# A change to a kernel

A Trainium2 kernel in Tile. Each change is traced through the code before it is run; then its result is given, and at the end why.

## The inputs

From the reference program:

~~~python
D_MODEL = 1024
BATCH = 1
SEQ = 512
DEPTH = 1
D_MIX = D_MODEL
N_MIXERS = 4
GROUP_W = D_MIX // N_MIXERS
HEAD_DIM = 64
N_HEADS_G = GROUP_W // HEAD_DIM
SSD_STATE = 128
SSD_CONV = 4
SSD_CHUNK = 128
RWKV_DECAY_LORA = 32
RWKV_A_LORA = 32
RWKV_GATE_LORA = 64
RWKV_GN_EPS = 64e-5
GLA_DK = GROUP_W // 2
GLA_HEAD_K = GLA_DK // N_HEADS_G
GLA_GATE_LORA = 16
GLA_GATE_TAU = 16.0
GLA_CHUNK = 64
MLSTM_CONV = 4
MLSTM_CHUNK = 64
N_EXPERTS = 32
TOP_K = 4
D_EXPERT = D_MODEL
SWIGLU_LIMIT = 7.0
SWIGLU_ALPHA = 1.702
EXPERT_BLOCK = 128
PLE_DIM = 256
DEEPNORM_ALPHA = (2 * DEPTH) ** 0.25
DEEPNORM_BETA = (8 * DEPTH) ** -0.25
LN_EPS = 1e-5
NORM_EPS = 1e-5
SSD_SPLITS = (GROUP_W, GROUP_W, SSD_STATE, SSD_STATE, N_HEADS_G)
RWKV_SPLITS = (GROUP_W, GROUP_W, GROUP_W, RWKV_DECAY_LORA, RWKV_A_LORA, RWKV_GATE_LORA)
GLA_SPLITS = (GLA_DK, GLA_DK, GROUP_W, GLA_GATE_LORA, GROUP_W)
MLSTM_SPLITS = (GROUP_W, GROUP_W, GROUP_W, N_HEADS_G, N_HEADS_G, GROUP_W)
~~~

The reference program's inputs, by name, type and shape:

~~~text
x: float32 [1, 512, 1024]
p: float32 [1, 1, 512, 256]
w_in: float32 [1, 1024, 3484]
w_out: float32 [1, 1024, 1024]
ln1_g: float32 [1, 1024]
ln1_b: float32 [1, 1024]
ssd_conv_w: float32 [1, 4, 512]
ssd_conv_b: float32 [1, 512]
ssd_a_log: float32 [1, 4]
ssd_dt_bias: float32 [1, 4]
ssd_d: float32 [1, 4]
ssd_norm_g: float32 [1, 256]
rwkv_mu: float32 [1, 896]
rwkv_w0: float32 [1, 256]
rwkv_w_up: float32 [1, 32, 256]
rwkv_a0: float32 [1, 256]
rwkv_a_up: float32 [1, 32, 256]
rwkv_g_up: float32 [1, 64, 256]
rwkv_k_k: float32 [1, 256]
rwkv_k_a: float32 [1, 256]
rwkv_r_k: float32 [1, 4, 64]
rwkv_ln_g: float32 [1, 256]
rwkv_ln_b: float32 [1, 256]
gla_gate_up: float32 [1, 16, 128]
gla_gate_b: float32 [1, 128]
gla_norm_g: float32 [1, 256]
mlstm_conv_w: float32 [1, 4, 512]
mlstm_conv_b: float32 [1, 512]
mlstm_i_b: float32 [1, 4]
mlstm_f_b: float32 [1, 4]
mlstm_norm_g: float32 [1, 256]
router_w: float32 [1, 1024, 32]
router_b: float32 [1, 32]
exp_w_gu: float32 [1, 32, 1024, 2048]
exp_b_gu: float32 [1, 32, 2048]
exp_w_down: float32 [1, 32, 1024, 1024]
exp_b_down: float32 [1, 32, 1024]
ple_gate_w: float32 [1, 1024, 1024]
ple_proj: float32 [1, 256, 1024]
ln2_g: float32 [1, 1024]
ln2_b: float32 [1, 1024]
~~~

## The kernel

This version passes the check below. Parts that the changes do not touch are left out, as marked.

~~~python
import math
from contextlib import ExitStack
import concourse.bass as bass
import concourse.tile as tile
from concourse import mybir
from concourse._compat import with_exitstack
F32 = mybir.dt.float32
F32R = mybir.dt.float32r
BF = mybir.dt.bfloat16
I32 = mybir.dt.int32
U32 = mybir.dt.uint32
AF = mybir.ActivationFunctionType
ALU = mybir.AluOpType
PSUM = bass.MemoryType.PSUM
DRAM = bass.MemoryType.DRAM
ALPHA = 2.0 ** 0.25
T = 512
D = 1024
E = 32
NT = 4
KT = 8
C0 = math.exp(-0.5)
SLOTS = {"rb": 14, "xh": 8, "wr": 2, "wh": 2, "wl": 2, "zb": 4, "zc": 7, "yy": 2, "rc": 4, "rd": 6, "mc": 5, "md": 4}
BANKS = {"r": 2, "o": 1, "p": 2, "m": 3}
RING2 = 8
RING3, XG, AB = 8, 2, 2
CAP = 96
NS = CAP // 32
OPT = {"conv": ("sx0",), "lnt": ("vv","va","aa","va"), "lov": ("zb",), "pl": (0,5,8,13,16,21), "pt": (), "em": 20, "wk": 6, "ml": 0, "hold": 0, "gm": (0,), "pe": 0, "order": "SABZDIgvLqmoM", "wm": (10,8,0), "bn": (), "ad": (), "rb": (2,0,3), "pf": {(0,1):15}, "ex": 4, "xq": 1, "aq": 1,  "ap": 2, "t1": (8,8), "pa": 1,  "op": ((2,1),(0,))}
EMPTY = 4096.0
BLOCKS = ["lora", "rk0", "rk1", "rr0", "rr1", "rv0", "rv1", "small", "sx0", "sx1", "sB", "sC",
          "mq0", "mq1", "mk0", "mk1", "gq", "gk"]
BI = {n: i for i, n in enumerate(BLOCKS)}
GROUPS = ["sz", "go", "mv", "gv", "mo"]
GI = {n: i for i, n in enumerate(GROUPS)}
PV = {}
def _pv(name, n):
    PV[name] = (sum(w for _, w in PV.values()), n)
# ... lines 39 to 41 left out
NPV = sum(w for _, w in PV.values())
@with_exitstack
def tile_hybrid_trunk(ctx: ExitStack, tc: tile.TileContext, A, out, dbg=None):
    nc = tc.nc
    v, s, g, pe, sy = nc.vector, nc.scalar, nc.gpsimd, nc.tensor, nc.sync
    const = ctx.enter_context(tc.tile_pool(name="const", bufs=1))
    dram = ctx.enter_context(tc.tile_pool(name="dram", bufs=1, space=DRAM))
    ident = const.tile([128, 128], F32, name="ident")
# ... lines 50 to 52 left out
    ones = const.tile([128, 128], F32, name="ones")
    v.memset(ones, 1.0)
    tri = const.tile([128, 128], F32, name="tri")
    g.affine_select(out=tri, in_=ones, compare_op=ALU.is_ge, fill=0.0, base=0,
                    pattern=[[1, 128]], channel_multiplier=-1)
    x1d = dram.tile([T, D], F32, name="x1d")
    accd = dram.tile([T, D], F32, name="accd")
    ovt = dram.tile([128, E + 2], F32, name="ovt")
    ove = dram.tile([128, 1], I32, name="ove")
    R = {
        "rankm": const.tile([128, NT, E], F32, name="rankm"),
        "aux": const.tile([128, NT, E, 5], BF, name="aux"),
        "cnt": const.tile([128, E], F32, name="cnt"),
        "biasd": dram.tile([96, 3 * D], BF, name="biasd"),
        "sel": const.tile([96, E], BF, name="sel"),
        "iota": const.tile([128, 128], BF, name="iota"), "iota3": const.tile([128, NS, 4, 32], BF, name="iota3"),
        "row": const.tile([128, 1], F32, name="row"), "auxi": const.tile([128, NT, 2], BF, name="auxi"), "mx": const.tile([128, NT, 8], F32, name="mx"), "oh": const.tile([128, NT, 4, E], BF, name="oh"),
    }
    rbp = ctx.enter_context(tc.tile_pool(name="rbp", bufs=1, side="right"))
# ... lines 72 to 76 left out
def _rsqrt(nc, pool, y, x, scale, eps, name):
    v = nc.vector
    z, a = pool.tile(y.shape, F32, name=name + "z"), pool.tile(y.shape, F32, name=name + "a")
# ... lines 80 to 95 left out
def mixers(tc, nc, A, rbp, dram, mix, ctx, ident, ones, tri, x1d, accd, R, dbg):
    v, s, g, pe, sy = nc.vector, nc.scalar, nc.gpsimd, nc.tensor, nc.sync
    mp = mix.enter_context(tc.tile_pool(name="mp", bufs=1))
    wk = mix.enter_context(tc.tile_pool(name="wk", bufs=1))
    wq = mix.enter_context(tc.tile_pool(name="wq", bufs=1))
    early = ExitStack()
    wrp = ctx.enter_context(tc.tile_pool(name="wrp", bufs=1, side="right"))
    wz = early.enter_context(tc.tile_pool(name="wz", bufs=1, side="right"))
    pg = mix.enter_context(tc.tile_pool(name="pg", bufs=1, space=PSUM))
    def tl(tag, shape, name, dtype=F32):
        return {"rb": rbp, "zb": wz, "zc": wz, "rd": wz, "wr": wrp, "yy": wq, "rc": wq, "mc": wq}.get(tag, wk).tile(shape, dtype, name=name, tag=tag, bufs=SLOTS[tag])
    def ps(tag, name):
        return pg.tile([128, 512], F32, name=name, tag=tag, bufs=BANKS[tag])
    def mm(o, l, r, start=True, stop=True, **kw):
        pe.matmul(o, l, r, start=start, stop=stop, **kw)
    def flat(t):
        return t.rearrange("p a b -> p (a b)")
    W2 = [128, 2, 512]
    def split(src, shape, name, hi="wh", lo="wl", raw="wr"):
        w = tl(raw, shape, name)
        sy.dma_start(w, src)
        wh, wl = tl(hi, shape, name + "h", F32R), tl(lo, shape, name + "l", F32R)
        s.activation(wh, w, AF.Copy)
        (v if (raw if raw == "zb" else name[:2]) in OPT["lov"] else g).tensor_sub(wl, w, wh.bitcast(F32))
        return wh, wl
    def wsplit(i):
        return split(A["wA"][i], [128, KT, 128], "w")
    def warm(n):
        p = ps("m", "warm")
        for _ in range(n):
            mm(p, wt[:, 0:128], wt)
    wt = mp.tile([128, 512], BF, name="wt")
# ... lines 128 to 132 left out
    pv = mp.tile([128, NPV], F32, name="pv")
    tv = mp.tile([128, 16], F32, name="tv")
    up = mp.tile([128, 256], F32, name="up")
    gup = mp.tile([128, 128], F32, name="gup")
    gv = mp.tile([128, 4, 256], F32, name="gv")
    for t_, n in ((pv, "pv"), (tv, "tv"), (up, "up")):
        nc.scalar.dma_start(t_, A[n])
    nc.scalar.dma_start(gup[96:112], A["gup"])
    nc.scalar.dma_start(flat(gv), A["gv"].to_broadcast([128, 1024]))
    def P(name, i=0, t=pv):
        o, n = PV[name]
        assert i < n
        return t[:, o + i:o + i + 1]
    omu = mp.tile([128, 7], F32, name="omu")
    v.tensor_scalar(omu, pv[:, 0:7], -1.0, 1.0, op0=ALU.mult, op1=ALU.add)
    pvh = mp.tile([128, NPV], F32, name="pvh")
    v.tensor_scalar(pvh, pv, 0.5, None, op0=ALU.mult)
    H = lambda name, i=0: P(name, i, pvh)
    kb = mp.tile([128, 2], F32, name="kb")
# ... lines 152 to 160 left out
    m64 = mp.tile([128, 2, 64], F32, name="m64")
    g.memset(m64, 1.0)
    for q in range(2):
        r = slice(64 * q, 64 * q + 64)
        for i in range(2):
            g.affine_select(out=m64[r, i], in_=m64[r, i], compare_op=ALU.is_ge, fill=0.0, base=-i,
                            pattern=[[1, 64]], channel_multiplier=-1)
    mbd = mp.tile([128, 128], F32, name="mbd")
    g.tensor_copy(mbd, tri)
    g.memset(mbd[0:64, 64:128], 0.0)
    def proj(name):
        i = BI[name]
        wh, wl = w0 if i == 0 else wsplit(i)
        p = ps("p", "pj")
        n = 0
        for a, b in ((wh, xh), (wl, xh), (wh, xl)):
            for k in range(KT):
                if i == 0 and n in (2, 4, 6):
                    warm(OPT["wm"][1])
                mm(p, a[:, k], b[k // 2][:, k % 2], start=(n == 0), stop=(n == 3 * KT - 1))
                n += 1
        return p
    def projt(name):
        i = GI[name]
        w = [split(A["wT"][i, h], [128, 4, 256], "w") for h in range(2)]
        for c in range(NT):
            tk = slice(128 * c, 128 * c + 128)
            p = ps("p", "pt")
            n = 0
            for a, b in ((0, xh), (1, xh), (0, xl)):
                for k in range(KT):
                    mm(p[:, 0:256], b[k // 2][:, k % 2, tk], w[k // 4][a][:, k % 4], start=(n == 0), stop=(n == 3 * KT - 1))
                    n += 1
            yield p[:, 0:256]
    Y = {}
    def finish_tm(name, k, i, y, tag, pt="m"):
        if k // 2 not in Y:
            Y[k // 2] = (tl(tag, W2, name + "h", F32R), tl(tag, W2, name + "l", F32R))
        yh, yl = Y[k // 2]
        tk = slice(128 * i, 128 * i + 128)
        p = ps(pt, "yT")
        for j in range(2):
            pe.transpose(p[:, 128 * j:128 * j + 128], y[:, 128 * j:128 * j + 128], ident)
        pp_ = p[:, 0:256].rearrange("p (j t) -> p j t", j=2)
        s.activation(yh[:, :, tk], pp_, AF.Copy)
        R["done"] = v.tensor_sub(yl[:, :, tk], pp_, yh[:, :, tk].bitcast(F32)).ins
        if dbg is not None and name in dbg:
            sy.dma_start(dbg[name][128 * i:128 * i + 128], y)
    def rsqrt(y, x, scale, eps, name):
        _rsqrt(nc, mp, y, x, scale, eps, name)
    def shift_mix(p, i, dst):
        s.activation(dst, p, AF.Copy, scale=omu[:, i:i + 1])
        v.scalar_tensor_tensor(dst[:, 1:], p[:, :511], P("mu", i), dst[:, 1:], op0=ALU.mult, op1=ALU.add)
    HP = [(j, p, slice(64 * p, 64 * p + 64)) for j in range(2) for p in range(2)]
    def rwkv():
# ... lines 216 to 221 left out
        for j in range(2):
            c = slice(128 * j, 128 * j + 128)
            p = ps("r", "zw")
            mm(p, up[0:32, c], lo[0:32])
            s.activation(sgw[:, j], p, AF.Tanh, scale=0.5, bias=H("w0", j))
            p = ps("r", "za")
            mm(p, up[32:64, c], lo[32:64])
            s.activation(aa[:, j], p, AF.Tanh, scale=0.5, bias=H("a0", j))
            p = ps("r", "zg")
            mm(p, up[64:128, c], lo[64:128])
            s.activation(gg[:, j], p, AF.Copy)
        rk_ = tl("rb", W2, "rk")
        for j in range(2):
# ... lines 235 to 239 left out
        cs = tl("zb", W2, "cs")
        v.tensor_tensor_scan(flat(cs), flat(ris), flat(sgw), 0.0, op0=ALU.mult, op1=ALU.add)
        v.tensor_sub(sgw, cs, sgw)
        ep, em, eex = tl("rb", W2, "ep"), tl("rb", W2, "em"), sgw
        s.activation(ep, cs, AF.Exp, scale=-C0 / 2)
        s.activation(em, cs, AF.Exp, scale=C0 / 2)
        s.activation(eex, sgw, AF.Exp, scale=-C0 / 2)
# ... lines 247 to 253 left out
        s.activation(rn, rn, AF.Exp, scale=-0.5, bias=kb[:, 0:1])
# ... lines 255 to 260 left out
        AR = [tl("rb", [128, 8, 2, 64], f"AR{j}") for j in range(2)]
        KB = [tl("rb", [128, 8, 2, 64], f"KB{j}") for j in range(2)]
# ... lines 263 to 267 left out
        pend = mp.tile([128, 2, 8, 1], F32, name="pend")
# ... lines 269 to 272 left out
        G = [tl("rb", [128, 2, 4, 2, 64], f"G{i}") for i in range(NT)]
        gd = dram.tile([2, NT, 2, 4, 32, 32], F32, name="gd")
# ... lines 275 to 314 left out
        td = [dram.tile([2, 2, 32, 512], F32, name=f"td{n}") for n in range(2)]
        for t_, src in zip(td, (Tx, Tn)):
            sy.dma_start(t_.rearrange("q d b n -> (q d b) n"), flat(src))
        AQ = tl("rb", [128, 32, 32], "AQ")
# ... lines 319 to 338 left out
        SS = mp.tile([128, 2, 2, 2, 64], F32, name="SS", tag="SS")
        g.memset(SS, 0.0)
        SP = mp.tile([128, 2, 64], F32, name="SP")
        def turned(c):
            tk = slice(64 * c, 64 * c + 64)
            KT_, VU = tl("rd", [128, 256], "KT"), tl("rd", [128, 4, 64], "VU")
            p_ = ps("o", "kT")
            for j in range(2):
                pe.transpose(p_[:, 128 * j:128 * j + 128], KB[j][:, c].rearrange("p a b -> p (a b)"), ident)
                pe.transpose(p_[0:64, 256 + 128 * j:384 + 128 * j], rv_[:, j, tk], ident)
            s.activation(KT_, p_[:, 0:256], AF.Copy)
            s.activation(VU[0:64].rearrange("p a b -> p (a b)"), p_[0:64, 256:512], AF.Copy)
            return KT_, VU
        ahead = turned(0)
        for c in range(8):
            i, cc = c // 2, c % 2
            S0, S1 = SS[:, c % 2], SS[:, (c + 1) % 2]
            KT_, VU = ahead
            if c < 7:
                ahead = turned(c + 1)
            W = tl("rd", [128, 4, 64], "W")
# ... lines 360 to 392 left out
            mu = mp.tile([128, 3, 4], F32, name=f"rmu{i}")
# ... lines 394 to 432 left out
    Z = {}
    q8 = lambda n: mp.tile([128, NT, 8], F32, name=n)
    q4 = lambda n: mp.tile([128, NT, 4], F32, name=n)
    def bc4(ap):
        return ap[:, None].to_broadcast([128, NT, 4])
    def group(name, fn, tag="zb"):
        t_ = Z[name] = tl(tag, [128, NT, 256], "z_" + name)
        for i, p in enumerate(projt(name)):
            if fn == "value":
                s.activation(t_[:, i], p, AF.Copy)
            else:
                s.activation(t_[:, i], p, AF.Tanh, scale=0.5)
            if fn == "silu":
                v.scalar_tensor_tensor(t_[:, i], t_[:, i], 1.0, p, op0=ALU.add, op1=ALU.mult)
    def small():
# ... lines 448 to 451 left out
        for i in range(NT):
            pe.transpose(p[:, 128 * i:128 * i + 128], sm[:, 128 * i:128 * i + 128], ident)
        v.tensor_copy(flat(smt), p)
        sx_, se, z1, z2, po = q8("spx"), q8("spe"), q8("spz"), q8("spz2"), q8("spp")
        v.tensor_tensor(sx_[:, :, 0:4], smt[:, :, 0:4], bc4(tv[:, 0:4]), op=ALU.add)
        v.scalar_tensor_tensor(sx_[:, :, 4:8], smt[:, :, 64:68], -1.0, bc4(tv[:, 8:12]), op0=ALU.mult, op1=ALU.subtract)
        ipre = q4("ipre")
        v.tensor_tensor(ipre, smt[:, :, 32:36], bc4(tv[:, 12:16]), op=ALU.add)
        v.scalar_tensor_tensor(se, sx_, -1.0, sx_, op0=ALU.mult, op1=ALU.min)
        s.activation(se, se, AF.Exp)
        v.tensor_scalar(z1, se, 2.0, None, op0=ALU.add)
        v.reciprocal(z1, z1)
# ... lines 464 to 471 left out
        Z["sp"], Z["ipre"] = sx_, ipre
        ris64 = tl("mc", [128, 512], "ris64")
        g.memset(ris64, 1.0)
        g.memset(ris64.rearrange("p (c t) -> p c t", t=64)[:, :, 0:1], 0.0)
        p = ps("m", "gz")
        mm(p, gup[96:112], sm[96:112])
        la, ge, eq = (tl("zc", [128, 512], n) for n in ("la", "ge", "eq"))
        s.activation(ge, p, AF.Abs, bias=P("ggb"))
        s.activation(ge, ge, AF.Exp, scale=-1.0)
        s.activation(ge, ge, AF.Ln, bias=kb[:, 1:2])
        v.tensor_scalar(la, p, P("ggb"), 0.0, op0=ALU.add, op1=ALU.min)
        v.tensor_sub(la, la, ge)
        v.tensor_tensor_scan(ge, ris64, la, 0.0, op0=ALU.mult, op1=ALU.add)
        s.activation(eq, ge, AF.Exp, scale=1.0 / 16)
        s.activation(ge, ge, AF.Exp, scale=-1.0 / 16)
        Z["la"], Z["ge"], Z["eq"] = la, ge, eq
    def wide(src, name, tag="mc"):
        t = tl(tag, [128, NT, 4, 32], name)
        g.memset(t, 0.0)
        v.tensor_copy(t[:, :, :, 0], src)
        return t.rearrange("p i h c -> p i (h c)")
    def rows_of(src, name, pt, tag):
        w = wide(src, name + "w", tag)
        p = ps(pt, name)
        for c in range(NT):
            pe.transpose(p[:, 128 * c:128 * c + 128], w[:, c], ident)
        return p
    def cols_of(rows, name, pt):
        p = ps(pt, name)
        for c in range(NT):
            pe.transpose(p[:, 128 * c:128 * c + 128], rows[:, 128 * c:128 * c + 128], ident)
        return p.rearrange("p (i h c) -> p i h c", i=NT, h=4)[:, :, :, 0]
    h64_ = lambda t: t.rearrange("p (h d) -> p h d", d=64)
    def ssd():
        sp = Z["sp"]
        xs, Bf, Cf = Z["xs"], Z["Bf"], Z["Cf"]
        sA, adt = mp.tile([128, 4], F32, name="sA"), q4("adt")
        s.activation(sA, tv[:, 4:8], AF.Exp)
        v.scalar_tensor_tensor(adt, sp[:, :, 0:4], -1.0, bc4(sA), op0=ALU.mult, op1=ALU.mult)
        p = ps("m", "acum")
        mm(p[:, 0:16], tri, flat(adt))
        mm(p[:, 16:32], ones, flat(adt))
        ac = mp.tile([128, 2, NT, 4], F32, name="ac")
        v.tensor_copy(ac.rearrange("p i a b -> p (i a b)"), p[:, 0:32])
        nac, dst_, etot, eac = q4("nac"), q4("dst"), q4("etot"), q4("eac")
        v.tensor_scalar(nac, ac[:, 0], -1.0, None, op0=ALU.mult)
        v.tensor_sub(dst_, ac[:, 1], ac[:, 0])
        s.activation(dst_, dst_, AF.Exp)
        s.activation(etot, ac[:, 1], AF.Exp)
        s.activation(eac, ac[:, 0], AF.Exp)
        aw = wide(adt, "adtw")
        p = ps("m", "acr")
        for c in range(NT):
            mm(p[:, 128 * c:128 * c + 128], aw[:, c], tri)
        acr = tl("mc", [128, 512], "acr")
        v.tensor_copy(acr, p)
        prev = mp.tile([128, 2, 4, 64], F32, name="prev")
        for c in range(NT):
            tk = slice(128 * c, 128 * c + 128)
            Lm = tl("mc", [128, 4, 128], "Lm")
            for h in range(4):
                g.partition_broadcast(Lm[:, h], acr[32 * h:32 * h + 1, tk])
                v.tensor_scalar(Lm[:, h], Lm[:, h], nac[:, c, h:h + 1], 0.0, op0=ALU.add, op1=ALU.min)
            s.activation(Lm, Lm, AF.Exp)
            p = ps("m", "G")
            mm(p[:, 0:128], Bf[:, tk], Cf[:, tk])
            pe.transpose(p[:, 128:256], Bf[:, tk], ident)
            for j in range(2):
                pe.transpose(p[:, 256 + 128 * j:384 + 128 * j], xs[j][:, tk], ident)
            Gm = tl("md", [128, 2, 128], "Gm")
            v.tensor_mul(Gm[:, 0], p[:, 0:128], tri)
            s.activation(Gm[:, 1], p[:, 128:256], AF.Copy)
            v.tensor_tensor(Lm, Lm, Gm[:, 0:1].to_broadcast([128, 4, 128]), op=ALU.mult)
            xc, xd = tl("md", [128, 4, 64], "xc"), tl("mc", [128, 2, 256], "xd")
            v.tensor_tensor(xc, h64_(p[:, 256:512]), sp[:, c, 0:4, None].to_broadcast([128, 4, 64]), op=ALU.mult)
            v.tensor_mul(xd[:, 0], p[:, 256:512], gv[:, 0])
            py = ps("m", "y")
            for h in range(4):
                mm(py[:, 64 * h:64 * h + 64], Lm[:, h], xc[:, h])
            if c:
                mm(py[:, 256:512], Cf[:, tk], flat(prev[:, c % 2]))
            if c < NT - 1:
                g.tensor_tensor(h64_(xd[:, 1]), xc, dst_[:, c, :, None].to_broadcast([128, 4, 64]), op=ALU.mult)
                p = ps("m", "st")
                mm(p[:, 0:256], Gm[:, 1], xd[:, 1])
                nx = prev[:, (c + 1) % 2]
                if c:
                    v.tensor_tensor(nx, prev[:, c % 2], etot[:, c, :, None].to_broadcast([128, 4, 64]), op=ALU.mult)
                    v.tensor_tensor(nx, nx, h64_(p[:, 0:256]), op=ALU.add)
                else:
                    v.tensor_copy(nx, h64_(p[:, 0:256]))
            if c:
                finish_tm("y_ssd", 0, c - 1, y, "yy")
            y = tl("md", [128, 256], "ys")
            v.tensor_tensor(y, xd[:, 0], py[:, 0:256], op=ALU.add)
            if c:
                yo = tl("md", [128, 256], "yo")
                v.tensor_tensor(h64_(yo), h64_(py[:, 256:512]), eac[:, c, :, None].to_broadcast([128, 4, 64]), op=ALU.mult)
                g.tensor_add(y, y, yo)
            v.tensor_mul(y, y, Z["sz"][:, c])
            sq, sr = tl("md", [128, 256], "sq"), mp.tile([128, 2], F32, name=f"srs{c}")
# ... lines 573 to 576 left out
    def mlstm():
        mq, mk, vm = Z["mq"], Z["mk"], Z["mv"]
        csp, Gr, one, nm = (tl("rc", [128, 512], n) for n in ("csp", "Gr", "one", "nm"))
        g.memset(one, 1.0)
        v.tensor_tensor_scan(csp, one, rows_of(Z["sp"][:, :, 4:8], "spf", "m", "mc"), 0.0, op0=ALU.mult, op1=ALU.add)
        v.tensor_tensor(Gr, csp, rows_of(Z["ipre"], "ipr", "m", "mc"), op=ALU.add)
        v.tensor_tensor_scan(nm, one, Gr, 0.0, op0=ALU.mult, op1=ALU.max)
        v.tensor_sub(csp, csp, nm)
        v.tensor_scalar(nm, nm, -1.0, None, op0=ALU.mult)
        gtm, emr = q4("gtm"), q4("emr")
        v.tensor_copy(gtm, cols_of(Gr, "gtm", "m"))
        s.activation(emr, cols_of(csp, "emr", "m"), AF.Exp)
        for i in reversed(range(NT)):
            ti = slice(128 * i, 128 * i + 128)
            nb = tl("mc", [128, 4, 128], "nb")
            pn = ps("m", "num")
            for h in range(4):
                j, hs = h // 2, slice(64 * (h % 2), 64 * (h % 2) + 64)
                g.partition_broadcast(nb[:, h], nm[32 * h:32 * h + 1, ti])
                Wm = tl("mc", [128, NT, 128], "Wm")
                for c in range(i):
                    s.activation(Wm[:, c], nb[:, h], AF.Exp, bias=gtm[:, c, h:h + 1])
                v.tensor_scalar(Wm[:, i], nb[:, h], gtm[:, i, h:h + 1], 0.0, op0=ALU.add, op1=ALU.min)
                s.activation(Wm[:, i], Wm[:, i], AF.Exp)
                Wv = flat(Wm[:, 0:i + 1])
                g.tensor_mul(Wm[:, i], Wm[:, i], tri)
                p = ps("m", "sc")
                for c in range(i + 1):
                    mm(p[:, 128 * c:128 * c + 128], mk[hs, j, 128 * c:128 * c + 128], mq[hs, j, ti])
                v.scalar_tensor_tensor(Wv, p[:, 0:128 * i + 128], 0.125, Wv, op0=ALU.mult, op1=ALU.mult)
                for c in range(i + 1):
                    mm(pn[:, 65 * h:65 * h + 65], Wm[:, c], vm[:, c, h], start=(h == 0 and c == 0),
                       stop=(h == 3 and c == i), skip_group_check=True)
            nd = pn[:, 0:260].rearrange("p (h d) -> p h d", d=65)
            rd = mp.tile([128, 5, 4], F32, name=f"rd{i}")
            v.tensor_copy(rd[:, 0], nd[:, :, 64])
            v.scalar_tensor_tensor(rd[:, 1], rd[:, 0], -1.0, rd[:, 0], op0=ALU.mult, op1=ALU.max)
            v.tensor_max(rd[:, 1], rd[:, 1], emr[:, i])
            v.reciprocal(rd[:, 1], rd[:, 1])
            y, sq = tl("md", [128, 256], "ym"), tl("md", [128, 256], "sqm")
            b64 = lambda t: t[:, :, None].to_broadcast([128, 4, 64])
            v.tensor_tensor(h64_(y), nd[:, :, 0:64], b64(rd[:, 1]), op=ALU.mult)
            v.scalar_tensor_tensor(y, Z["mo"][:, i], 1.0, y, op0=ALU.add, op1=ALU.mult)
# ... lines 620 to 625 left out
            v.tensor_tensor(h64_(y), h64_(y), b64(rd[:, 4]), op=ALU.mult)
            (v if i in OPT["gm"] else g).tensor_mul(y, y, gv[:, 3])
            finish_tm("y_mlstm", 6, i, y, "rb", "o")
    def gla():
# ... lines 630 to 635 left out
        for h in range(4):
            r = slice(32 * h, 32 * h + 32)
            v.scalar_tensor_tensor(qb[h // 2][r, h % 2], pq[r], 32 ** -0.5, eq[r], op0=ALU.mult, op1=ALU.mult)
        ki, kd = la, ge
        v.tensor_mul(ki, proj("gk"), ge)
        c64 = lambda t: t.rearrange("p (c t) -> p c t", t=64)
        elast = c64(eq)[:, :, 63:64]
        g.tensor_tensor(c64(kd), c64(ki), elast.to_broadcast([128, 8, 64]), op=ALU.mult)
        p = ps("m", "kdt")
        for c in range(NT):
            pe.transpose(p[:, 128 * c:128 * c + 128], kd[:, 128 * c:128 * c + 128], ident)
        kdt = tl("mc", [128, NT, 128], "kdt")
        s.activation(flat(kdt), p, AF.Copy)
        gs = tl("mc", [128, 8, 64], "gs")
        g.memset(gs[:, 0], 0.0)
        pc = [ps("m", "ct0"), ps("m", "ct1")]
        for c in range(7):
            i, cp = c // 2, c % 2
            r = slice(64 * cp, 64 * cp + 64)
            for h in range(4):
                mm(pc[cp][32 * h:32 * h + 32, 64 * i:64 * i + 64], kdt[r, i, 32 * h:32 * h + 32],
# ... lines 657 to 661 left out
        for c in range(NT):
            tk = slice(128 * c, 128 * c + 128)
            p = ps("m", "ga")
            for i in range(2):
                mm(p[:, 256 * i:256 * i + 256], ki[:, tk], qb[i][:, :, tk])
            at = tl("mc", [128, 4, 128], "at")
            v.tensor_tensor(at, p.rearrange("p (h t) -> p h t", h=4), mbd[:, None].to_broadcast([128, 4, 128]),
                            op=ALU.mult)
            po = ps("m", "go")
            for h in range(4):
                mm(po[:, 64 * h:64 * h + 64], at[:, h], vg[:, c, 64 * h:64 * h + 64], start=(h == 0), stop=(h == 3),
                   skip_group_check=True)
            for cp in range(2):
                if c == 0 and cp == 0:
                    continue
                t64 = slice(128 * c + 64 * cp, 128 * c + 64 * cp + 64)
                for h in range(4):
                    mm(po[64 * cp:64 * cp + 64, 64 * h:64 * h + 64], qb[h // 2][:, h % 2, t64], gs[:, 2 * c + cp],
                       start=False, skip_group_check=True)
            if c:
                finish_tm("y_gla", 4, c - 1, y, "xh")
            sq, y = tl("md", [128, 256], "sqg"), tl("md", [128, 256], "yg")
            gr = mp.tile([128, 2, 4], F32, name=f"grs{c}")
# ... lines 685 to 698 left out
        v.tensor_copy(R["row"], it[:, 0:1])
# ... lines 700 to 718 left out
    def residual():
# ... lines 720 to 725 left out
        L["rb"] = mp.tile([128, E], F32, name="rb")
        sy.dma_start(L["rb"], A["rb"].to_broadcast([128, E]))
        lnT = mp.tile([128, 2, KT], F32, name="lnT")
# ... lines 729 to 736 left out
        L["rs"] = mp.tile([128, E], F32, name="rsum")
# ... lines 738 to 743 left out
    def mixed(p, i, kq, w, first, last):
        tk = slice(128 * i, 128 * i + 128)
        for kk in range(2):
            for y, u in ((0, 0), (1, 0), (0, 1)):
                mm(p, Y[kq][y][:, kk, tk], w[u][:, kk], start=(first and kk + y + u == 0), stop=(last and kk + u == 2))
    def added(p, i, h, total=None):
        hs = slice(512 * h, 512 * h + 512)
        if total is None:
            v.tensor_add(xt[i][:, hs], xt[i][:, hs], p)
        else:
            v.scalar_tensor_tensor(xt[i][:, hs], p, 1.0, xt[i][:, hs], op0=ALU.mult, op1=ALU.add, accum_out=total)
    def wout(h, kq, *tags):
        return split(A["wO"][h, kq], [128, 2, 512], "wo", *tags)
    seq = ["rb"] * 7 + ["r2"] * RING2 + ["rb"] * (SLOTS["rb"] - 9) + ["wr"] * 2 + ["r3"] * RING3 + ["rb"] * 2
    room = {**SLOTS, "r2": RING2, "r3": RING3, "pp": NT}
    def raw(look=False):
        n = R["n"]
        if n < len(seq) + OPT["ex"]:
            tag = (seq[:-2] + ["pp"] * OPT["ex"] + seq[-2:])[n]
        else:
            tag = seq[(n - OPT["ex"]) % len(seq)]
        if look:
            return tag, R["at"].get(tag, 0) % room[tag]
        R["n"] += 1
        R["at"][tag] = R["at"].get(tag, 0) + 1
        return R["pools"][tag].tile([128, D], F32, name="w", tag=tag, bufs=room[tag])
    def ahead(n):
        for _ in range(n):
            R["taken"].append(raw(look=True))
            w = raw()
            sy.dma_start(w, A["we"][0, len(R["pre"])])
            R["pre"].append(w)
# ... lines 776 to 792 left out
    mi = mp.tile([128, NT, 8], U32, name="mi")
    st = mp.tile([128, NT, 2], F32, name="st")
    ag = mp.tile([128, NT, 2], F32, name="ag")
    rs = mp.tile([128, NT, 2], F32, name="rs")
    mskb = mp.tile([128, NT, E], BF, name="mskb")
    i32f = mp.tile([128, E], F32, name="i32f")
    trib, onb = mp.tile([128, 128], BF, name="trib"), mp.tile([128, 128], BF, name="onb")
    def norm1(i):
        for h in range(2):
            if h == 1 and OPT["hold"]:
                p = banks[i]
                mixed(p, i, 3, w3[h], False, True)
            else:
                p = ps("m" if OPT["hold"] else "pr"[(i + h) % 2], "mix")
                mixed(p, i, 3, w3[h], True, True)
            added(p, i, h, st[:, i, h:h + 1])
        v.tensor_scalar(ag[:, i, 0:1], st[:, i, 0:1], st[:, i, 1:2], -1.0 / D, op0=ALU.add, op1=ALU.mult)
        s.activation(mp.tile([128, D], BF, name="dev", tag="SS"), xt[i], AF.Square, bias=ag[:, i, 0:1], accum_out=ag[:, i, 1:2])
        rsqrt(rs[:, i, 0:1], ag[:, i, 1:2], 1.0 / D, 1e-5, f"ln{i}")
# ... lines 812 to 852 left out
    def xs():
        Z["xs"] = [conv(f"sx{j}", "scw", "scb", j) for j in range(2)]
    def bc():
        Z["Bf"] = conv("sB", "scw", "scb", 2)
        Z["Cf"] = conv("sC", "scw", "scb", 3)
    def go():
        group("go", "silu")
        for i in range(NT):
            g.tensor_mul(Z["go"][:, i], Z["go"][:, i], gv[:, 2])
    def qk():
        for nm, i in (("mq", 0), ("mk", 2)):
            Z[nm] = tl("rb", W2, nm)
            for j in range(2):
                conv(f"{nm}{j}", "mcw", "mcb", i + j, Z[nm][:, j])
    def mvs():
        Z["mv"] = mp.tile([128, NT, 4, 65], F32, name="mv")
        g.memset(Z["mv"][:, :, :, 64:65], 1.0)
        for i, p in enumerate(projt("mv")):
            s.activation(Z["mv"][:, i, :, 0:64], h64_(p), AF.Copy)
# ... lines 872 to 877 left out
    R["bp"] = ctx.enter_context(tc.tile_pool(name="bp", bufs=1, side="right"))
    R["bias"] = R["bp"].tile([96, 3 * D], BF, name="bias")
    R["ring2"] = ctx.enter_context(tc.tile_pool(name="ring2", bufs=RING2, side="right"))
# ... lines 881 to 911 left out
def moe(ctx, tc, nc, A, ident, rbp, R, x1d, accd, ovt, ove, out, dbg):
    v, s, g, pe, sy = nc.vector, nc.scalar, nc.gpsimd, nc.tensor, nc.sync
    ring2, bias = R["ring2"], R["bias"]
    xp = ctx.enter_context(tc.tile_pool(name="xp", bufs=1))
    xg = [xp.tile([128, NS, 256], F32, name=f"xg{i}", tag=f"xg{i}") for i in range(XG)]
    g.memset(xg[0], 0.0)
    ep = ctx.enter_context(tc.tile_pool(name="ep", bufs=1))
    hp = ctx.enter_context(tc.tile_pool(name="hp", bufs=1))
    dp = ctx.enter_context(tc.tile_pool(name="dp", bufs=2))
    R["pools"]["r3"] = ctx.enter_context(tc.tile_pool(name="ring3", bufs=RING3))
    tp = ctx.enter_context(tc.tile_pool(name="tp", bufs=1))
    R["pools"]["pp"] = tp
    ppt = []
    pp = ctx.enter_context(tc.tile_pool(name="pp", bufs=1, space=PSUM))
    def bank(tag, name):
        return pp.tile([128, 512], F32, name=name, tag=tag, bufs={"tr": 2, "gu": 3, "dn": 3}[tag])
    x1q, accq = (t.rearrange("t (c n) -> (t c) n", c=4) for t in (x1d, accd))
    ixs = ep.tile([128, E, NS], I32, name="ixs")
    gate = ep.tile([128, E, NS], F32, name="gate")
    off = ep.tile([128, 1], F32, name="off")
    for c in range(4):
        g.memset(off[32 * c:32 * c + 32], 4 * EMPTY + c)
    def onehots(e, pool):
        pt = pool.tile([128, NT, NS, 128], BF, name="pt")
        for i in range(NT):
            v.tensor_scalar(pt[:, i].rearrange("p s c -> p (s c)"), R["iota3"].rearrange("p s c t -> p (s c t)"),
                            R["rankm"][:, i, e:e + 1], None, op0=ALU.is_equal)
        return pt
    def place(e, src):
        t = dp.tile([128, NS], F32, name="tok")
        v.tensor_add(t, src[:, :, 0], src[:, :, 1])
        return v.tensor_scalar(ixs[:, e], t, 4.0, off, op0=ALU.mult, op1=ALU.add)
    def picked(pt, rhs, n):
        p = bank("tr", "tr")
        m = None
        for s_ in range(NS):
            for i in range(NT):
                m = ordered(pe.matmul(p[:, 8 * s_:8 * s_ + n], pt[:, i, s_], rhs(i), start=(s_ == 0 and i == 0),
                                      stop=(s_ == NS - 1 and i == NT - 1), skip_group_check=True))
        d = dp.tile([128, NS, 5], F32, name="d")
        v.tensor_copy(d[:, :, 0:n], p[:, 0:8 * NS].rearrange("p (a b) -> p a b", b=8)[:, :, 0:n])
        return m, d
    state = {"pin": False}
    def ordered(m):
        if state["pin"]:
            tc.keep_in_program_order(m)
        return m
    def first():
        m, d = picked(onehots(0, ep), lambda i: R["auxi"][:, i], 2)
        x = place(0, d)
        return m.ins, x.ins, load(0)
    def gates():
        mx, oh = R["mx"], R["oh"]
        gt, gs = ep.tile([128, NT, 4], F32, name="gt"), ep.tile([128, NT], F32, name="gs")
# ... lines 966 to 970 left out
        og = dp.tile([128, NT, 4, E], F32, name="og", bufs=1)
        v.tensor_tensor(og, oh, gt[:, :, :, None].to_broadcast([128, NT, 4, E]), op=ALU.mult)
        gw = ep.tile([128, NT, E], F32, name="gw")
# ... lines 974 to 980 left out
    def dispatch(e):
        _, d = picked(onehots(e, dp), lambda i: R["aux"][:, i, e], 5)
        if e:
            place(e, d)
        t = dp.tile([128, NS], F32, name="gsum")
        v.tensor_add(t, d[:, :, 2], d[:, :, 3])
        v.tensor_add(gate[:, e], t, d[:, :, 4])
    def load(e):
        for s_ in range(NS):
            last = g.indirect_dma_start(out=xg[e % XG][:, s_], out_offset=None, in_=x1q,
                                        in_offset=bass.IndirectOffsetOnAxis(ap=ixs[:, e, s_:s_ + 1], axis=0),
                                        bounds_check=4 * T - 1, oob_is_err=False).ins
        return last
# ... lines 994 to 1016 left out
    def pump():
        while len(ring) < len(srcs) and unit(None, srcs[len(ring)]):
            pass
    for i in range(len(srcs)):
        kept[i] = False
    def used(i):
        kept[i] = True
        pump()
    def turned(sources, name):
        p = bank("tr", "tr")
        out = []
        for n, src in enumerate(sources):
            for j in range(2):
                ordered(pe.transpose(p[:, 256 * n + 128 * j:256 * n + 128 * j + 128], src[:, 128 * j:128 * j + 128], ident))
        for n, nm in enumerate(name):
            t = hp.tile([128, 2, 128], F32, name=nm, tag=nm[0], bufs=2 * NS)
            s.activation(t.rearrange("p a b -> p (a b)"), p[:, 256 * n:256 * n + 256], AF.Copy)
            out.append(t)
        return out
    def xq(e, s_):
        return xg[e % XG][:, s_]
    def opened(e, tag, o, w):
        p = bank(tag, tag)
        sel = R["sel"][:, e:e + 1].to_broadcast([96, 32])
        for c in range(4):
            with tc.issue_after(mm0) if e == 0 else ExitStack():
                ordered(pe.matmul(p[32 * c:32 * c + 32, 0:w], sel, bias[:, o + w * c:o + w * c + w], start=True, stop=False,
                                  tile_position=(0, 32 * c)))
        return p
    def up(p, e, xT, ks, last):
        for k in ks:
            for c in range(4):
                w = ring[base(e) + 2 * k + c // 2][:, 512 * (c % 2):512 * (c % 2) + 512]
                ordered(pe.matmul(p[32 * c:32 * c + 32], xT[:, k % 2, 32 * (k // 2):32 * (k // 2) + 32], w,
                                  start=False, stop=(k == KT - 1), tile_position=(0, 32 * c)))
            if last:
                used(base(e) + 2 * k)
                used(base(e) + 2 * k + 1)
    def down(p, e, hT, ks, last):
        m = None
        for k in ks:
            for c in range(4):
                w = ring[base(e) + 16 + k][:, 256 * c:256 * c + 256]
                m = ordered(pe.matmul(p[32 * c:32 * c + 32, 0:256], hT[:, k % 2, 32 * (k // 2):32 * (k // 2) + 32], w,
                                      start=False, stop=(k == KT - 1), tile_position=(0, 32 * c)))
            if last:
                used(base(e) + 16 + k)
        return m
    def swiglu(p):
        a, b, c = (dp.tile([128, 256], F32, name=n, tag=n, bufs=AB) for n in "abc")
        v.tensor_scalar(a, p[:, 0:256], 7.0, None, op0=ALU.min)
        s.activation(c, a, AF.Sigmoid, scale=1.702)
        v.tensor_scalar(b, p[:, 256:512], 7.0, -7.0, op0=ALU.min, op1=ALU.max)
        v.scalar_tensor_tensor(b, b, 1.0, a, op0=ALU.add, op1=ALU.mult)
        v.tensor_mul(b, b, c)
        return b
    def put(e, s_, p):
        y = dp.tile([128, 256], F32, name="y", bufs=4)
        last = s.activation(y, p[:, 0:256], AF.Copy, scale=gate[:, e, s_:s_ + 1]).ins
        return last, g.indirect_dma_start(out=accq, out_offset=bass.IndirectOffsetOnAxis(ap=ixs[:, e, s_:s_ + 1], axis=0),
                                          in_=y, in_offset=None, compute_op=ALU.add, bounds_check=4 * T - 1,
                                          oob_is_err=False).ins
    def embed():
        at = base(OPT["em"]) - 3
        pT, *pw = ring[at:at + 3]
        for i in range(NT):
            ppt.append(tp.tile([128, D], F32, name=f"pp{i}", tag="pp", bufs=NT))
# ... lines 1084 to 1092 left out
    def blocks():
        fl, pos, M = (ep.tile([128, 4, E], F32, name=n) for n in ("ofl", "opos", "oM"))
# ... lines 1095 to 1097 left out
        on = ep.tile([128, 4 * E], F32, name="oon")
        v.memset(on, 1.0)
        v.tensor_tensor_scan(f2(pos), on, f2(fl), 0.0, op0=ALU.mult, op1=ALU.add)
        tot = ep.tile([128, 1], I32, name="otot")
        v.tensor_copy(tot, pos[:, 3, E - 1:E])
        v.tensor_scalar(pos, pos, R["row"], -1.0, op0=ALU.subtract, op1=ALU.add)
        v.scalar_tensor_tensor(M, pos, 0.0, fl, op0=ALU.is_equal, op1=ALU.mult)
        tab = ep.tile([128, E + 2], F32, name="otab")
# ... lines 1106 to 1111 left out
        idx = ep.tile([128, E], F32, name="oidx")
        v.scalar_tensor_tensor(idx, R["iota"][:, 0:E], -1.0, tab[:, 0:E], op0=ALU.add, op1=ALU.mult)
        v.tensor_reduce(tab[:, E + 1:E + 2], idx, axis=mybir.AxisListType.X, op=ALU.add)
        ei = ep.tile([128, 1], I32, name="oei")
# ... lines 1116 to 1118 left out
        row = ep.tile([1, 128], I32, name="orow")
        sy.dma_start(row, ove.rearrange("p o -> o p"))
        return tot, row
    def overflow(then):
        with tc.tile_pool(name="ov", bufs=1) as ov:
            n = nc.values_load(tot[0:1, 0:1], min_val=0, max_val=24)
            with tc.For_i(0, n, 1) as j:
                e = nc.values_load(row[0:1, bass.ds(j, 1)], engines=[mybir.EngineType.SP], min_val=0, max_val=E - 1)
                tab = ov.tile([128, E + 2], F32, name="tab")
                sy.dma_start(tab, ovt[bass.ds(j, 1)].to_broadcast([128, E + 2]))
                w32 = ov.tile([128, NT, E], F32, name="w32")
                rk = ov.tile([128, NT, 4], F32, name="rk")
# ... lines 1131 to 1137 left out
                ax = ov.tile([128, NT, 5], BF, name="ax")
                v.tensor_copy(ax[:, :, 0:2], R["auxi"])
                v.tensor_copy(ax[:, :, 2:5], rk[:, :, 1:4])
                pt = ov.tile([128, NT, 128], BF, name="pt")
# ... lines 1142 to 1145 left out
                d = ov.tile([128, 8], F32, name="d")
                gi_ = ov.tile([128, 1], I32, name="gi")
# ... lines 1148 to 1151 left out
                def big(name):
                    return ring2.tile([128, D], F32, name=name, tag="r2", bufs=RING2)
# ... lines 1154 to 1158 left out
                def turn_(src, n, name):
                    t = big(name).rearrange("p (k t) -> p k t", t=128)
                    for h in range(n // 4):
                        p = bank("tr", "tr")
                        for k in range(4):
                            pe.transpose(p[:, 128 * k:128 * k + 128], src[:, 512 * h + 128 * k:512 * h + 128 * k + 128],
                                         ident)
                        v.tensor_copy(t[:, 4 * h:4 * h + 4].rearrange("p a b -> p (a b)"), p)
                    return t
                def product(ps, xT, units, view, o):
                    for k in range(KT):
                        wt = big("wt")
                        sy.dma_start(wt[:, None], A["we"][bass.ds(e, 1), units[k]].rearrange("o p n -> p o n"))
                        for i in range(2):
                            pe.matmul(ps[i], xT[:, k], view(wt, i), start=(k == 0), stop=(k == KT - 1))
                    bb = big("bb")
                    sy.dma_start(bb, A["bias"][bass.ds(e, 1), o:o + D].to_broadcast([128, D]))
                    for i in range(2):
                        t = view(bb, i)
                        v.tensor_add(t, t, ps[i].rearrange("p (c n) -> p c n", n=256))
                    return bb
# ... lines 1180 to 1212 left out
        more = e + 1 < E
# ... lines 1214 to 1250 left out
    def weights(src, pools, q=sy):
        turn[0] += 1
        w = ring2.tile([128, D], F32, name="w", tag="r2", bufs=RING2)
        q.dma_start(w, src)
        hi, lo = (pools[i][0].tile([128, D], F32R, name=x, tag=pools[i][1], bufs=pools[i][2]) for i, x in enumerate(("wh", "wl")))
        s.activation(hi, w, AF.Copy)
        (g if turn[0] % 8 in OPT['pt'] else v).tensor_sub(lo, w, hi.bitcast(F32))
        return hi, lo
    r3 = R["pools"]["r3"]
    def transposed(src):
        hi, lo = (r3.tile([128, KT, 128], F32R, name="h" + x, tag="r3", bufs=RING3) for x in "hl")
        for h in range(2):
            p = bank("tr", "tr")
            for k in range(4):
                pe.transpose(p[:, 128 * k:128 * k + 128], src[:, 512 * h + 128 * k:512 * h + 128 * k + 128], ident)
            p = p.rearrange("p (k t) -> p k t", t=128)
            s.activation(hi[:, 4 * h:4 * h + 4], p, AF.Copy, scale=ALPHA)
            v.scalar_tensor_tensor(lo[:, 4 * h:4 * h + 4], p, ALPHA, hi[:, 4 * h:4 * h + 4].bitcast(F32), op0=ALU.mult,
                                   op1=ALU.subtract)
        return hi, lo
# ... lines 1271 to 1273 left out
    tl = ctx.enter_context(tc.tile_pool(name="tl", bufs=1))
    l2 = []
    def finish():
        hs = []
        for i in range(NT):
            hs.append(ring2.tile([128, D], F32, name=f"h{i}", tag="r2", bufs=RING2))
# ... lines 1280 to 1283 left out
        if not l2:
            l2.extend(xp.tile([128, D], F32, name=n, tag=f"xg{i}") for i, n in enumerate(("l2g", "l2b")))
# ... lines 1286 to 1288 left out
        for i in range(NT):
            hT = transposed(hs[i])
            cuts = [slice(0, 512), slice(512, D)] if i < NT - 1 else [slice(0, 512), slice(512, 768), slice(768, D)]
            st = tl.tile([128, 3, 6], F32, name="st", bufs=2)
            q = None
            for h, n in enumerate(cuts):
# ... lines 1295 to 1302 left out
                a = dp.tile([128, 512], F32, name="sg", tag="gs"[h % 2] + "t", bufs=1)[:, :w]
# ... lines 1304 to 1307 left out
            ag = tl.tile([128, 4], F32, name="ag", bufs=2)
# ... lines 1309 to 1317 left out
_INS = ['x', 'p', 'w_in', 'w_out', 'ln1_g', 'ln1_b', 'ssd_conv_w', 'ssd_conv_b', 'ssd_a_log', 'ssd_dt_bias', 'ssd_d',
# ... lines 1319 to 1322 left out
_OUTS = [((1, 512, 1024), 'float32')]
def _lay_out(inp, experts=True):
    import numpy as np
    a = {k: np.asarray(v) for k, v in inp.items()}
# ... lines 1327 to 1376 left out
def kernel(**inputs):
# ... lines 1378 to 1384 left out
    for name, a in _lay_out({n: inputs[n] for n in _INS}).items():
        arrays[f"in_{name}_dram"] = a
        A[name] = nc.dram_tensor(f"in_{name}_dram", a.shape, _mybir.dt.from_np(a.dtype), kind="ExternalInput").ap()
    outs = []
    for i, (shape, dtype) in enumerate(_OUTS):
        dt = _mybir.dt.from_np(_np.dtype(dtype))
        outs.append(nc.dram_tensor(f"out_{i}_dram", shape, dt, kind="ExternalOutput").ap())
# ... lines 1392 to 1396 left out
~~~

## The check

Each version is built for the chip and then run in the instruction-level simulator with its race detector on. The run must end, and the outputs must be finite and agree with the reference within bounds. A version can fail by a data race, a semaphore race, a deadlock, NaN or inf, wrong values, a read of memory that it has not written, or a refusal by the build. The simulator fills memory that was never written with NaN and refuses most reads of bytes that still belong to an earlier tile. Tile gives a tile its slot at its first write; tiles of one tag take their slots in the order in which the code first writes them, while other ready work may be reordered; a deadlock over slots is found when the kernel is built.

## Change 1, to the kernel above

~~~diff
--- before.py
+++ after.py
@@ -168,6 +168,11 @@
     mbd = mp.tile([128, 128], F32, name="mbd")
     g.tensor_copy(mbd, tri)
     g.memset(mbd[0:64, 64:128], 0.0)
+    idb, neg = mp.tile([128, 128], BF, name="idb"), mp.tile([128, 128], BF, name="neg")
+    v.tensor_copy(idb, ident)
+    v.tensor_scalar(neg, tri, -1.0, 1e9, op0=ALU.add, op1=ALU.mult)
+    def masked4(p):
+        mm(p, idb, neg[:, None].to_broadcast([128, 4, 128]), start=False, stop=True, skip_group_check=True)
     def proj(name):
         i = BI[name]
         wh, wl = w0 if i == 0 else wsplit(i)
@@ -519,29 +524,25 @@
         s.activation(dst_, dst_, AF.Exp)
         s.activation(etot, ac[:, 1], AF.Exp)
         s.activation(eac, ac[:, 0], AF.Exp)
-        aw = wide(adt, "adtw")
-        p = ps("m", "acr")
-        for c in range(NT):
-            mm(p[:, 128 * c:128 * c + 128], aw[:, c], tri)
-        acr = tl("mc", [128, 512], "acr")
-        v.tensor_copy(acr, p)
         prev = mp.tile([128, 2, 4, 64], F32, name="prev")
         for c in range(NT):
             tk = slice(128 * c, 128 * c + 128)
             Lm = tl("mc", [128, 4, 128], "Lm")
+            p = ps("m", "acr")
             for h in range(4):
-                g.partition_broadcast(Lm[:, h], acr[32 * h:32 * h + 1, tk])
-                v.tensor_scalar(Lm[:, h], Lm[:, h], nac[:, c, h:h + 1], 0.0, op0=ALU.add, op1=ALU.min)
-            s.activation(Lm, Lm, AF.Exp)
+                mm(p[:, 128 * h:128 * h + 128], adt[:, c, h:h + 1].to_broadcast([128, 128]), tri, start=(h == 0), stop=False,
+                   skip_group_check=True)
+            masked4(p)
+            for h in range(4):
+                s.activation(Lm[:, h], p[:, 128 * h:128 * h + 128], AF.Exp, bias=nac[:, c, h:h + 1])
             p = ps("m", "G")
             mm(p[:, 0:128], Bf[:, tk], Cf[:, tk])
             pe.transpose(p[:, 128:256], Bf[:, tk], ident)
             for j in range(2):
                 pe.transpose(p[:, 256 + 128 * j:384 + 128 * j], xs[j][:, tk], ident)
-            Gm = tl("md", [128, 2, 128], "Gm")
-            v.tensor_mul(Gm[:, 0], p[:, 0:128], tri)
-            s.activation(Gm[:, 1], p[:, 128:256], AF.Copy)
-            v.tensor_tensor(Lm, Lm, Gm[:, 0:1].to_broadcast([128, 4, 128]), op=ALU.mult)
+            Gm = tl("md", [128, 128], "Gm")
+            v.tensor_tensor(Lm, Lm, p[:, None, 0:128].to_broadcast([128, 4, 128]), op=ALU.mult)
+            s.activation(Gm, p[:, 128:256], AF.Copy)
             xc, xd = tl("md", [128, 4, 64], "xc"), tl("mc", [128, 2, 256], "xd")
             v.tensor_tensor(xc, h64_(p[:, 256:512]), sp[:, c, 0:4, None].to_broadcast([128, 4, 64]), op=ALU.mult)
             v.tensor_mul(xd[:, 0], p[:, 256:512], gv[:, 0])
@@ -553,7 +554,7 @@
             if c < NT - 1:
                 g.tensor_tensor(h64_(xd[:, 1]), xc, dst_[:, c, :, None].to_broadcast([128, 4, 64]), op=ALU.mult)
                 p = ps("m", "st")
-                mm(p[:, 0:256], Gm[:, 1], xd[:, 1])
+                mm(p[:, 0:256], Gm, xd[:, 1])
                 nx = prev[:, (c + 1) % 2]
                 if c:
                     v.tensor_tensor(nx, prev[:, c % 2], etot[:, c, :, None].to_broadcast([128, 4, 64]), op=ALU.mult)
@@ -588,25 +589,36 @@
         s.activation(emr, cols_of(csp, "emr", "m"), AF.Exp)
         for i in reversed(range(NT)):
             ti = slice(128 * i, 128 * i + 128)
-            nb = tl("mc", [128, 4, 128], "nb")
-            pn = ps("m", "num")
+            nb, wd = tl("mc", [128, 4, 128], "nb"), tl("mc", [128, 4, 128], "wd")
+            pn, p = ps("m", "num"), ps("m", "nb")
             for h in range(4):
-                j, hs = h // 2, slice(64 * (h % 2), 64 * (h % 2) + 64)
-                g.partition_broadcast(nb[:, h], nm[32 * h:32 * h + 1, ti])
+                mm(p[:, 128 * h:128 * h + 128], ident[:, 32 * h:32 * h + 1].to_broadcast([128, 128]), nm[:, ti], start=(h == 0), stop=False,
+                   skip_group_check=True)
+            if i:
+                s.activation(flat(nb), p, AF.Copy)
+            masked4(p)
+            for h in range(4):
+                s.activation(wd[:, h], p[:, 128 * h:128 * h + 128], AF.Exp, bias=gtm[:, i, h:h + 1])
+            hs = lambda h: (slice(64 * (h % 2), 64 * (h % 2) + 64), h // 2)
+            for q in range(2):
+                p = ps("m", "sc")
+                for n in range(2):
+                    mm(p[:, 128 * n:128 * n + 128], mk[*hs(2 * n + q), ti], mq[*hs(2 * n + q), ti])
+                v.scalar_tensor_tensor(wd[:, q::2], p[:, 0:256].rearrange("p (n t) -> p n t", n=2), 0.125, wd[:, q::2], op0=ALU.mult,
+                                       op1=ALU.mult)
+            for h in range(4):
+                mm(pn[:, 65 * h:65 * h + 65], wd[:, h], vm[:, i, h], start=(h == 0), stop=(i == 0 and h == 3), skip_group_check=True)
+            for h in range(4) if i else ():
                 Wm = tl("mc", [128, NT, 128], "Wm")
                 for c in range(i):
                     s.activation(Wm[:, c], nb[:, h], AF.Exp, bias=gtm[:, c, h:h + 1])
-                v.tensor_scalar(Wm[:, i], nb[:, h], gtm[:, i, h:h + 1], 0.0, op0=ALU.add, op1=ALU.min)
-                s.activation(Wm[:, i], Wm[:, i], AF.Exp)
-                Wv = flat(Wm[:, 0:i + 1])
-                g.tensor_mul(Wm[:, i], Wm[:, i], tri)
+                Wv = flat(Wm[:, 0:i])
                 p = ps("m", "sc")
-                for c in range(i + 1):
-                    mm(p[:, 128 * c:128 * c + 128], mk[hs, j, 128 * c:128 * c + 128], mq[hs, j, ti])
-                v.scalar_tensor_tensor(Wv, p[:, 0:128 * i + 128], 0.125, Wv, op0=ALU.mult, op1=ALU.mult)
-                for c in range(i + 1):
-                    mm(pn[:, 65 * h:65 * h + 65], Wm[:, c], vm[:, c, h], start=(h == 0 and c == 0),
-                       stop=(h == 3 and c == i), skip_group_check=True)
+                for c in range(i):
+                    mm(p[:, 128 * c:128 * c + 128], mk[*hs(h), 128 * c:128 * c + 128], mq[*hs(h), ti])
+                v.scalar_tensor_tensor(Wv, p[:, 0:128 * i], 0.125, Wv, op0=ALU.mult, op1=ALU.mult)
+                for c in range(i):
+                    mm(pn[:, 65 * h:65 * h + 65], Wm[:, c], vm[:, c, h], start=False, stop=(h == 3 and c == i - 1), skip_group_check=True)
             nd = pn[:, 0:260].rearrange("p (h d) -> p h d", d=65)
             rd = mp.tile([128, 5, 4], F32, name=f"rd{i}")
             v.tensor_copy(rd[:, 0], nd[:, :, 64])
~~~

### Trace

**1. Hunks in order.**
- a: `idb`, `neg` (pool `mp`, BF, [128,128]) and helper `masked4`, one 512-column matmul.
- b: ssd drops `adtw` and `acr` (tag `mc`). Each trip takes an `m` bank "acr", four broadcast matmuls, a mask matmul and four Exps into `Lm`.
- c: `Gm` becomes [128,128] (tag `md`). `Lm` is multiplied by `p[:, None, 0:128]` from PSUM, with no `tri`.
- d: the "st" matmul takes `Gm` whole.
- e: mlstm builds `nb` and a new `wd` (tag `mc`) from bank "nb", computes the diagonal in two "sc" banks into `wd`, and opens `pn` with the diagonal. `Wm` now holds only c < i.

**2. The mask constant.** `neg = (tri + -1.0) * 1e9`, and `tri` is kept where t − s ≥ 0 (`channel_multiplier=-1`, pattern `[[1, 128]]`). So `neg` is 0 for t ≥ s and about −1e9 (finite in bf16) for t < s. `idb.T @ neg` gives `neg[s,t]`, repeated four times: moving free size 4·128 = 512, one bank. Both operands are BF and both are written by the Vector engine from `ident` and `tri` before use. The 2-D output with a 3-D moving operand has the same form as `mm(p[:, 256 * i:256 * i + 256], ki[:, tk], qb[i][:, :, tk])`. The two tiles add 512 bytes a partition; the pool total cannot be formed from the printed lines.

**3. Does the accumulation in bank "acr" work?** The h=0 matmul has `start=True`: by the Trainium skill's PSUM page it clears the written-bits of the whole 2 KiB bank over all four quadrants, then sets columns 0:128. At h=1, `start=False` meets clear bits on 128:256 and overwrites; h=2 and h=3 likewise. `masked4` then finds 512 set columns and adds. Had each h used start, the mask add would overwrite some columns; `start=(h == 0)` avoids that. All write one tile, whose bank-level dependencies keep queue order, and matmuls complete in program order.

**4. Values of `Lm`.** The stationary operand `adt[:, c, h:h+1].to_broadcast([128, 128])` has 128 columns of step 0, so out[m,t] = Σ_s adt[s]·tri[s,t], the inclusive sum at t, on every partition m. Bias `nac[:, c, h]` is minus the sum at s, taken from the `tri` matmul into `ac`. Kept places give exp(a_t − a_s) with a non-positive argument, since `adt` carries −1 times exp(`tv`), with softplus from `sp`. Masked places give exp(−1e9 + small) = 0. The lost `min(.,0)` mattered for the masked half alone, where growth could overflow; that half is now zero. Losing `tri` in `Gm[:, 0]` is covered too: 0 times a finite G is 0.

**5. Operands in hunk c.** `v.tensor_tensor(Lm, Lm, p[:, None, 0:128]...)` has a single PSUM input, within the limit of one. `Gm` receives columns 128:256, the transposed B, by ACT; "st" uses it as [128 t, 128 state]. Slot order on `md` stays Gm, xc, ys, yo, sq, and in code order `finish_tm` still reads the previous `y` before the new `ys` is written.

**6. Bank count in ssd.** `m` has 3 banks. Trip 0: acr, G, y, st. acr is released by its Exps, G by its readers. Trip 1: acr, G, y, st, then yT in `finish_tm` while `py` is still unread. Live then: `py`, st until the DVE adds, yT: three at most. The readers of st precede yT in code and depend on nothing after it. Trip 3 has no st. Does the next acr wait on something behind it? Only on whichever bank of `m` comes free first, whose readers come earlier. No cycle forms. Lines 573–576 are left out.

**7. mlstm broadcast.** `ident[:, 32h:32h+1]` spread over 128 columns selects row 32h of `nm[:, ti]`. The contraction reads all 128 rows of `nm`, where the old broadcast read one row: are the others finite? `wide` memsets its tile to 0.0 before column 0 is filled, so after transposition the other rows are zeros, and the scans, max and negation keep them 0. No NaN times zero arises.

**8. The read inside the open group.** For i=3: four matmuls, then `s.activation(flat(nb), p, AF.Copy)` before `masked4` supplies `stop=True`. The PSUM page allows a synchronised read of a partial sum, and `stop` has no hardware effect. The later mask write follows that read by a tracked write-after-read dependency, so `nb` holds the unmasked row for c < i. For i=0 the copy is skipped and the loop over c < i is empty; the unwritten `nb` has no reader and, taking its slot at first write, no slot.

**9. Diagonal scores.** q=0: heads 0 and 2, partitions 0:64, j = 0 and 1. q=1: heads 1 and 3, partitions 64:128. Each bank thus gets only one row tile, which answers the page's warning about different row tiles in one bank. The second matmul's default start clears bits, not data, and nothing accumulates there. `wd[:, q::2]` is [128,2,128] over heads q and q+2, matching n. Masked entries remain 0, and on the diagonal Gr[s] ≤ max up to t keeps Exp at most 1.

**10. `pn`.** Diagonal h=0 starts, covering columns 0:65; h=1..3 overwrite 65:130, 130:195 and 195:260 with clear bits. The off-diagonal matmuls all use `start=False` and add. i=3 ends at h=3, c=2; i=1 ends at c=0; i=0 ends on the diagonal. First writes on `m`: nb, sc, sc, pn, then sc per head with `pn` held. The previous `pn` is drained by DVE lines earlier in code, and yT takes tag "o", so slots keep turning.

**11. Tag `mc`, five slots.** Trip i=3: nb, wd, then four `Wm` over three remaining slots. Each `Wm` is released by its own `pn` matmuls; `nb` lasts to the h=3 Exps. Each tile is 2 KiB, the former size. Lines 620–625 are left out.

**12. Weighing.** No fault was followed to a failure. The riskiest new access is the ACT read of bank "nb" between open-group matmuls, closed by the tracked dependency before `masked4(p)`. The unseen pool total is the remaining doubt. The forecast is that the version passes.

Verdict before the run: it passes the check (chance of passing: 83 in 100).

### Result

The version passed the check. It also gave the right result on a Trainium2 chip.

## Why change 1 passed

A near version failed with a data race:

~~~text
PsumBankConflict: PSUM bank conflict (core 0): PE WRITE(sc_2892) and the earlier PE WRITE(sc_2892) both use PSUM bank 0, partitions 0-31, and nothing orders them: the earlier instruction is PE instruction #1471 and engine PE is only synchronized with PE instructions through #1453. PSUM collision: two Tensor Engine matmuls from different row tiles (stationary operands at SBUF partitions 0 and 64, tiling mode 64x128) write the same PSUM bank quadrant (partitions 0-127 and 0-127) without ordering. The PE array runs different row tiles of one tiling mode concurrently; on trn2 this is NRT error 1004 (PSUM_COLLISION) at 4 or more fp32 columns per matmul and silently wrong sums at 1-2 columns.
[cut]
~~~

From that version to this one:

~~~diff
--- before.py
+++ after.py
@@ -601,8 +601,10 @@
                 s.activation(wd[:, h], p[:, 128 * h:128 * h + 128], AF.Exp, bias=gtm[:, i, h:h + 1])
             hs = lambda h: (slice(64 * (h % 2), 64 * (h % 2) + 64), h // 2)
-            p = ps("m", "sc")
-            for h in range(4):
-                mm(p[:, 128 * h:128 * h + 128], mk[*hs(h), ti], mq[*hs(h), ti])
-            v.scalar_tensor_tensor(flat(wd), p, 0.125, flat(wd), op0=ALU.mult, op1=ALU.mult)
+            for q in range(2):
+                p = ps("m", "sc")
+                for n in range(2):
+                    mm(p[:, 128 * n:128 * n + 128], mk[*hs(2 * n + q), ti], mq[*hs(2 * n + q), ti])
+                v.scalar_tensor_tensor(wd[:, q::2], p[:, 0:256].rearrange("p (n t) -> p n t", n=2), 0.125, wd[:, q::2], op0=ALU.mult,
+                                       op1=ALU.mult)
             for h in range(4):
                 mm(pn[:, 65 * h:65 * h + 65], wd[:, h], vm[:, i, h], start=(h == 0), stop=(i == 0 and h == 3), skip_group_check=True)
~~~

The place most easily broken is the diagonal score product in `mlstm`. Heads sit on SBUF partitions 0 or 64 by `slice(64 * (h % 2), 64 * (h % 2) + 64)`, so their matmuls contract 64 rows and use different row tiles. The near version wrote all four heads in turn into one bank: `for h in range(4): mm(p[:, 128 * h:128 * h + 128], mk[*hs(h), ti], mq[*hs(h), ti])`. Neighbouring heads alternate the row tile.

The message names `sc_2892` on both sides, "stationary operands at SBUF partitions 0 and 64", bank 0, with nothing ordering the two. The pair is two heads of this loop: both writes go to one "sc" tile, the off-diagonal "sc" tile takes a single `hs(h)`, and the repair changes this loop alone. Which two heads they are, the instruction numbers do not say. Disjoint columns do not help. The deciding rule stands in the message and on the Trainium skill's PSUM page: different row tiles may not write one PSUM bank at the same time, and software must order them. Tile gives two TensorE instructions queue order only.

The passing lines take a bank per parity: `for q in range(2): p = ps("m", "sc")`, with heads `2 * n + q`. For q=0 these are heads 0 and 2 at partition 0; for q=1, heads 1 and 3 at partition 64. The off-diagonal loop uses a single `hs(h)` per bank. The new `pn`, "acr" and "nb" products contract all 128 rows.

The trace in hindsight. Step 9 decided it: it put heads 0 and 2 in one bank, heads 1 and 3 in another, and named the row-tile warning. Step 6's count, "Live then: `py`, st until the DVE adds, yT: three at most", holds: the last use of trip 1's G bank in code order, `v.tensor_mul(xd[:, 0], p[:, 256:512], gv[:, 0])`, precedes `py`. The passing run settles the doubts over the pool total in step 2 and over slots in steps 6, 10 and 11. Steps 6 and 11, which touch left-out lines, said so.

To carry over. When matmuls that contract 64 rows are gathered into one PSUM bank, check the start partition of each stationary operand: different row tiles of one tiling mode that write the same bank quadrant need separate banks or an ordering between them, even when their columns are disjoint.
